# A change to a kernel

A Trainium2 kernel in raw Bass. Each change is traced through the code before it is run; then its result is given, and at the end why.

## The inputs

From the reference program:

~~~python
D_MODEL = 1024
BATCH = 1
SEQ = 256
DEPTH = 2
N_MIXERS = 2
N_CONV = (DEPTH + 1) // 2
N_ATTN = DEPTH // 2
CONV_WIDTH = 31
N_HEADS = 8
HEAD_DIM = D_MODEL // (2 * N_HEADS)
V_DIM = 2 * HEAD_DIM
Q_BLOCK = 128
NUM_BUCKETS = 32
MAX_EXACT = NUM_BUCKETS // 2
MAX_DISTANCE = 128
D_FF = int(math.ceil(8 * D_MODEL / 3 / 256) * 256)
PLE_DIM = 256
EPS = 1e-6
DEPTH_2 = 1
CHUNK = 64
SGU_BLOCK = 128
D_A = 1024
A_GROUPS = 8
A_GROUP_DIM = D_A // A_GROUPS
D_B = 1024
POOL_WINDOWS = (2, 4, 8, 16)
B_GROUPS = len(POOL_WINDOWS)
B_GROUP_DIM = D_B // B_GROUPS
D_C = 1024
CONV_WIDTH_2 = 3
N_BRANCH = 3
SPLIT_SIZES = (D_A, D_A, D_A, D_B, D_B, D_C, D_C, D_C, D_C, N_BRANCH * D_MODEL)
N_IN = sum(SPLIT_SIZES)
SPLIT_OFFSETS = tuple(int(o) for o in np.cumsum(SPLIT_SIZES)[:-1])
RMS_EPS = 1e-6
LN_EPS = 1e-5
_drawn_inputs = setup_inputs
def setup_inputs(seed=0):
    out = dict(first_inputs(seed))
    for name, value in second_inputs(seed + 1).items():
        if name != "x":
            out[name + "_2"] = value
    return out
def setup_inputs(seed=0):
    import zlib
    import numpy as np
    out = dict(_drawn_inputs(seed))
    spreads = {}
    factors = {'conv_b_pw1': 3.064,
     'conv_ln_b': 3.394,
     'attn_q_norm_g': 2.681,
     'attn_k_norm_g': 2.743,
     'attn_lambda_k2': 4.135,
     'ple_norm_g': 5.14,
     'sgu_ln_g_2': 8.0,
     'sgu_ln_b_2': 48.807,
     'sgu_b_2': 8.0,
     'pool_b_2': 8.0,
     'pool_scale_2': 3.62,
     'conv_b_2': 50.073,
     'attn_lambda_k1': 2.856}
    for name, (base, spread) in spreads.items():
        noise = np.random.default_rng([zlib.crc32(name.encode()), seed]).standard_normal(out[name].shape)
        drawn = base * np.exp(spread * noise) if base else spread * noise
        out[name] = __import__('jax').numpy.asarray(drawn.astype(out[name].dtype))
    for name, factor in factors.items():
        out[name] = (out[name] * factor).astype(out[name].dtype)
    return out
~~~

## The kernel

This version passes the check below. Parts that the changes do not touch are left out, as marked.

~~~python
import math
from contextlib import ExitStack
import numpy as np
import concourse.bass as bass
from concourse import mybir
F32 = mybir.dt.float32
F32R = mybir.dt.float32r
I32 = mybir.dt.int32
ALU = mybir.AluOpType
ACT = mybir.ActivationFunctionType
AX = mybir.AxisListType.X
P = 128
SEQ, D = 256, 1024
TT = SEQ // P
KB = D // P
# ... lines 16 to 18 left out
HEADS = 8
HD = 64
NBUCKET = 32
EPS = 1e-6
LN_EPS_2 = 1e-5
LAMBDA_INIT = 0.8 - 0.6 * math.exp(-0.3)
NEG = -1e30
WINDOWS = (2, 4, 8, 16)
HALF = 2048
# ... lines 28 to 33 stand in the diff
          ("wout", 4)]
G, NPIECE = {}, 0
for _name, _n in STREAM:
    G[_name] = NPIECE
# ... lines 38 to 50 left out
POOL_LO = (*range(2, 11), G["ffn0"] + 34, G["ffn1"] + 34)
PW_AT = {f: q for q, f in enumerate(PW_ORDER)}
# ... lines 53 to 58 stand in the diff
        def sb(name, shape, dt=F32):
            return ctx.enter_context(nc.sbuf_tensor(name, shape, dt))
# ... lines 61 to 66 left out
        x_hi = sb("x_hi", [P, KB, SEQ], F32R)
        x_lo = sb("x_lo", [P, KB, SEQ], F32R)
        z_hi = sb("z_hi", [P, KB, SEQ], F32R)
        z_lo = sb("z_lo", [P, KB, SEQ], F32R)
# ... lines 71 to 73 left out
        st = sb("st", [P, 96])
        st2 = sb("st2", [P, 64])
# ... lines 76 to 79 left out
        bias_row = sb("bias_row", [HEADS, 384])
# ... lines 81 to 104 left out
        row_b2 = view(8432, D)
        p_t0 = view(9456, 2, SEQ)
# ... lines 107 to 122 left out
        qk_v, qk_tmp = view(7168, 16), view(7184, 16)
# ... lines 124 to 160 left out
        def S(name):
            if name not in ev:
                ev[name] = sem(name)
            return ev[name]
# ... lines 165 to 169 left out
        def col(name, i=0, n=1):
            return prm[:, PCOL[name] + i:PCOL[name] + i + n]
# ... lines 172 to 176 left out
        def _(sp):
            for t in range(TT):
                sp.dma_start(h[:, t, :], x_tok[t * P:(t + 1) * P, :]).then_inc(S(f"ld_h{t}"), 16)
# ... lines 180 to 185 stand in the diff
                sp.dma_start(out[t * P:(t + 1) * P, :], av[:, t, :]).then_inc(S("stored"), 16)
            sp.wait_ge(S("stored"), 16 * TT)
        def bcast(src, i, n=1):
            return bass.AP(src.tensor, i * D, [[0, P], [D, n], [1, D]]) if n > 1 else \
                bass.AP(src.tensor, i * D, [[0, P], [1, D]])
        @block.tensor
        def _(pe):
# ... lines 193 to 198 left out
            def end(key, b, ins, piece=None, release=None):
                if release is None:
                    frees[b] += 1
                    release = (bank_free[b], frees[b])
# ... lines 203 to 214 left out
            def tok(ap, k, t):
                return ap[:, k, t * P:(t + 1) * P]
# ... lines 217 to 223 stand in the diff
                    for t in range(TT):
                        b = t
                        if ready:
                            ready(a, t)
# ... lines 228 to 233 stand in the diff
                        if a == 1:
                            end((key, t), b, ins, g0 + 1 if t == 1 else None, release(t) if release else None)
                        elif t == 1:
                            ins.then_inc(w_used, 1)
                        for step in hooks.get((a, t), ()):
                            step()
                    if a == 0 and between:
                        between()
            def transpose_job(key, src, wait, gain, direct=False):
# ... lines 243 to 254 left out
            def h_release(m, n):
                return lambda t: (S("h_done"), 4 * m + 2 * n + t + 1)
            def h_job(m, n, t):
                transpose_job((m, n, t), h[:, t, n * 512:(n + 1) * 512], (S("h_done"), 4 * m + 2 * n + t + 1), True,
                              m in DIRECT)
            def h_jobs(m, n):
                for t in range(TT):
                    h_job(m, n, t)
            def ready_from(m):
                def ready(a, t):
# ... lines 265 to 280 left out
            def feature_piece(key, g, b, release=None, ready=None):
                lo_ready(pe, g)
                begin(b)
                for c in range(2):
                    for k in range(KB):
                        if ready and c == 0 and k % 4 == 0:
                            ready(k // 4)
                        w = slice(k * 256 + c * P, k * 256 + (c + 1) * P)
                        ins = mm3(banks[b][:, c * SEQ:(c + 1) * SEQ], w_hi[:, g % SPLIT, w], w_lo[:, g % SPLIT, w],
# ... lines 290 to 296 stand in the diff
                    n = job_no[("hid", layer, i)] = len(job_no)
                    b = 2 + n % 2
# ... lines 299 to 332 left out
                for i in range(GU):
                    token_chunk(("gu", layer, i), g0 + gu_at(i), x_hi, x_lo, ready=ready_from(m) if i == 0 else None,
                                release=lambda t: (S("hidden"), 2 * (GU * layer + i) + t + 1),
                                between=(lambda: hidden_job(i - 1)) if i else None,
                                hooks=later(m, 1) if i == 0 else {})
# ... lines 338 to 340 left out
            def ple(layer, m):
                g0 = G[f"ple{layer}"]
# ... lines 343 to 361 left out
            def pw1(f):
                q = PW_AT[f]
                feature_piece(("pw1", f), G["pw1"] + q, (0, 1, 4, 7)[q % 4], (S("u"), q + 1),
                              ready=(lambda n: wait_job(("x", n, 0), ("x", n, 1))) if q == 0 else None)
# ... lines 366 to 375 left out
            def mean_of(f, first=False, last=False):
                if first:
                    begin(0)
                if f < CONV_PE:
                    pe.wait_ge(S("conv"), f + 1)
                else:
                    pe.wait_ge(S("conv_pe"), f - CONV_PE + 1)
# ... lines 383 to 400 stand in the diff
            for f in range(KB):
                pe.wait_ge(S("y_sq"), f // 2 + 1)
                ins = pe.matmul(banks[7][:, 0:SEQ], inv_d, sq[:, f, :], start=f == 0, stop=f == KB - 1)
# ... lines 404 to 412 stand in the diff
            def logits(hd):
                def go():
# ... lines 415 to 422 left out
            def group_logits(hd):
                def go():
                    hg = hd // 4
                    wait_job(("qk", hg, 0, 0), ("qk", hg, 0, 1), ("qk", hg, 1, 0), ("qk", hg, 1, 1))
# ... lines 427 to 461 left out
            token_chunk(("q", 1), g + 4, x_hi, x_lo,
                        hooks={(0, 1): [qk_jobs(0, 0)], (1, 0): [qk_jobs(0, 1)], (1, 1): [group_logits(0), logits(1)]})
            token_chunk(("k", 1), g + 6, x_hi, x_lo,
                        hooks={(0, 0): [logits(2)], (0, 1): [weights(0)], (1, 0): [logits(3)]})
            token_chunk(("v", 0), g + 8, x_hi, x_lo, release=lambda t: (S("v_copied"), t + 1),
                        hooks={(0, 0): [weights(1)], (0, 1): [qk_jobs(1, 0)], (1, 0): [weights(2)]})
            token_chunk(("v", 1), g + 10, x_hi, x_lo, release=lambda t: (S("v_copied"), t + 3),
                        hooks={(0, 0): [qk_jobs(1, 1)], (0, 1): [group_logits(4), logits(5)],
# ... lines 470 to 482 left out
            for name in ("av", "au"):
                for n in range(2):
                    token_chunk((name, n), G[name] + 2 * n, x_hi, x_lo,
                                ready=ready_from(5) if name == "av" and n == 0 else None,
                                hooks=later(5, 1) if name == "av" and n == 0 else {})
# ... lines 488 to 555 left out
            for n in range(2):
                token_chunk(("wb", n), G["wb"] + 2 * n, z_hi, z_lo, ready=job_ready("yb") if n == 0 else None,
                            hooks={(0, 0): [y_jobs("yb", au, 1)]} if n == 0 else {})
# ... lines 559 to 568 left out
            for n in range(2):
                token_chunk(("wout", n), G["wout"] + 2 * n, x_hi, x_lo, ready=job_ready("merged") if n == 0 else None,
                            hooks={(0, 0): [y_jobs("merged", merged, 1)]} if n == 0 else {},
                            release=h_release(6, n))
        def take(eng, key):
            s, v, b, _ = filled[key]
            eng.wait_ge(s, v)
            return banks[b], bank_free[b]
# ... lines 577 to 579 left out
        def _(pool):
            n = [0]
            def link(ins):
                n[0] += 1
                ins.then_inc(pool_step, 1)
                pool.wait_ge(pool_step, n[0])
# ... lines 586 to 598 left out
            pool.tensor_tensor(st2[:, 48:50], st2[:, 60:62], st2[:, 56:58], ALU.pow).then_inc(S("x_r"), 1)
            def build_taps(i):
                at = PCOL["dw_q"] + ROUNDS * QUADS * i
                pool.tensor_tensor(taps_of[:, i, :, :, :].rearrange("p q j c -> p (q j) c"),
                                   lanes.unsqueeze(1).to_broadcast([P, ROUNDS * QUADS, LANE]),
                                   prm[:, at:at + ROUNDS * QUADS].unsqueeze(2).to_broadcast([P, ROUNDS * QUADS, LANE]),
                                   ALU.mult).then_inc(S("taps_built"), 1)
            def low(g):
                pool.wait_ge(hi_done, g + 1)
                pool.tensor_tensor(w_lo[:, g % SPLIT, :], raw[:, g % RAW, :], w_hi[:, g % SPLIT, :].bitcast(F32),
                                   ALU.subtract).then_inc(S("lo_pool"), 1)
# ... lines 610 to 639 stand in the diff
            pool.dma_start(sgu_t, sgu_w).then_inc(S("ld_sgu"), 16)
            low(G["ffn1"] + 34)
            pool.wait_ge(S("ld_sgu"), 32)
# ... lines 643 to 647 left out
            pool.dma_start(pool_row, bcast(rows, 3, 2)).then_inc(S("ld_pool"), 16)
# ... lines 649 to 651 left out
            pool.dma_start(final_row, bcast(rows, 5)).then_inc(S("ld_final"), 16)
            for t in range(TT):
# ... lines 654 to 656 left out
                pool.tensor_tensor(st2[:, 12 + t:13 + t], st2[:, 58 + t:59 + t], st2[:, 56:57], ALU.pow).then_inc(S("out_r"), 1)
        @block.scalar
        def _(act):
            fed = [0]
            def feed(to):
                while fed[0] <= min(to, NPIECE - 1):
                    g = fed[0]
                    act.wait_ge(raw_loaded[g % RAW], 16 * (g // RAW + 1))
                    if g >= SPLIT:
                        act.wait_ge(w_used, g - SPLIT + 1)
                    act.activation(w_hi[:, g % SPLIT, :], raw[:, g % RAW, :], ACT.Copy).then_inc(hi_done, 1)
                    fed[0] += 1
            def ahead(g):
                feed(g + SPLIT - 1)
            tables = [0]
            def table(func):
                c = 10 + tables[0]
                tables[0] += 1
                act.activation(st[:, c:c + 1], ident[:, 0:1], func)
            def split_hi(key, dst, k0, w):
                freed(act, ("tr",) + key)
                src = stage[:, job_no[key] % 2, :].rearrange("p (k c) -> p k c", k=4)
                act.activation(dst[:, k0:k0 + 4, w], src, ACT.Copy).then_inc(S("t_hi"), 1)
# ... lines 680 to 692 stand in the diff
                    if 4 * m + 2 * n >= 2:
                        act.wait_ge(S("h_ss"), 4 * m + 2 * n + t - 1)
                    act.activation((junk if m < 6 else junk_f)[:, t * 512:(t + 1) * 512], h[:, t, n * 512:(n + 1) * 512],
                                   ACT.Square, accum_out=st[:, 4 * (m % 2) + 2 * n + t:4 * (m % 2) + 2 * n + t + 1]) \
                       .then_inc(S("h_ss"), 1)
            def plain_hi(key, dst, k0, w):
                bank, _ = take(act, ("tr",) + key)
                src = bank[:, :].rearrange("p (k c) -> p k c", k=4)
                act.activation(dst[:, k0:k0 + 4, w], src, ACT.Copy).then_inc(S("t_hi"), 1)
            def ffn(layer, m, gname):
                g0 = G[f"ffn{layer}"]
                def hidden_hi(i):
                    bank, _ = take(act, ("tr", "hid", layer, i))
                    k0 = (2 * i) % KB
                    act.activation(z_hi[:, k0:k0 + 2, :], bank[:, :].rearrange("p (k s) -> p k s", k=2),
                                   ACT.Copy).then_inc(S("t_hi"), 1)
                for i in range(GU):
# ... lines 710 to 716 left out
                    for t in range(TT):
                        bank, _ = take(act, (("gu", layer, i), t))
                        if i:
                            act.wait_ge(S("hidden"), 2 * (GU * layer + i - 1) + t + 1)
                        act.activation(silu_t[:, t, :], bank[:, 0:256], ACT.Silu,
                                       scale=st2[:, 2 * m + t:2 * m + t + 1]).then_inc(S("silu"), 1)
                        if i == 0 and t == 0:
                            ahead(g + 1)
                    if i >= 2 and i % 2 == 0:
                        ahead(g0 + down_at(i // 2 - 1))
# ... lines 727 to 736 stand in the diff
                g0 = G[f"ple{layer}"]
                for n in range(2):
                    ahead(g0 + 2 * n)
# ... lines 740 to 743 left out
                    for t in range(TT):
# ... lines 745 to 749 left out
                        act.activation(gate_t[:, t, :], bank[:, :], ACT.Sigmoid,
                                       scale=st2[:, 2 * m + t:2 * m + t + 1]).then_inc(free, 1)
                h_stats(m + 1, 1)
                h_split(m + 1, 1)
            def p_split(layer):
                act.wait_ge(S(f"ld_p{layer}"), 16)
                act.activation(z_hi[:, KB - 2:KB, :], p_t1[:, :, :] if layer else p_t0, ACT.Copy).then_inc(S("p_hi"), 1)
            def proj_copy(layer):
                for t in range(TT):
                    for n in range(2):
                        bank, free = take(act, ("proj", layer, t, n))
                        act.activation(pp[:, t, n * 512:(n + 1) * 512], bank[:, :], ACT.Copy).then_inc(free, 1)
# ... lines 762 to 768 left out
            act.activation(x_s[:, 0, :], h[:, 0, :], ACT.Copy, scale=st2[:, 48:49]).then_inc(S("x_scaled"), 1)
            act.dma_start(p_t0, p_feat[0]).then_inc(S("ld_p0"), 16)
            act.dma_start(p_t1[:, :, :], p_feat[1]).then_inc(S("ld_p1"), 16)
            feed(0)
# ... lines 773 to 778 stand in the diff
                if q >= 2:
                    act.wait_ge(S("u"), q - 1)
                act.activation(sig[:, q % 2, :], bank[:, SEQ:2 * SEQ], ACT.Sigmoid, bias=col("b_g", f)).then_inc(S("sig"), 1)
            def conv_out(f):
                bank, _ = take(act, ("conv", f))
                act.activation(y[:, f, :], bank[:, 0:SEQ], ACT.Identity, bias=col("dw_b", f)).then_inc(S("conv_pe"), 1)
            act.wait_ge(S("consts"), 4)
            def store(f):
                act.wait_ge(S("u"), PW_AT[f] + 1)
                act.dma_start(u_scr[f - CONV_PE], u_pad[:, slot[f], :]).then_inc(S("u_out"), 16)
            def spread(f):
                i = f - CONV_PE
                act.wait_ge(S("u_out"), 16 * (i + 1))
                if i >= 3:
                    take(act, ("conv", f - 3))
                for t0 in range(4):
                    act.dma_start(u_rows[i % 3][t0 * LANE:(t0 + 1) * LANE, :, :],
                                  bass.AP(u_scr.tensor, i * P * PADDED + t0, [[PADDED, LANE], [LANE * PADDED, QUADS], [1, SPREAD]])) \
                       .then_inc(S(f"ld_u{i % 3}"), 16)
# ... lines 798 to 827 stand in the diff
                act.wait_ge(S("centred"), f + 1)
                act.activation(sq[:, 2 * f:2 * f + 2, :], y[:, 2 * f:2 * f + 2, :], ACT.Square).then_inc(S("y_sq"), 1)
            for t, n_ in ((0, 0), (0, 1)):
                bank, free = take(act, ("proj", 0, t, n_))
                act.activation(pp[:, t, n_ * 512:(n_ + 1) * 512], bank[:, :], ACT.Copy).then_inc(free, 1)
            for f in range(KB):
                act.wait_ge(S("scaled"), f // 2 + 1)
                act.activation(v_f[:, f, :], y[:, f, :], ACT.Silu, scale=col("ln_g", f), bias=col("ln_b", f)) \
                   .then_inc(S("v_act"), 1)
                if f % 2:
                    if f == KB - 1:
# ... lines 839 to 844 stand in the diff
            ahead(G["pw2"] + 2)
            ahead(G["pw2"] + 3)
# ... lines 847 to 851 left out
            ple(0, 1)
            ahead(G["qkv"])
# ... lines 854 to 860 stand in the diff
            def qk_evac(hg, i):
                for t in range(TT):
                    bank, free = take(act, (("qk"[i], hg), t))
                    if hg:
                        freed(act, ("tr", "qk", 0, i, t))
                    act.activation(qk_t[:, i, t, :], bank[:, :], ACT.Copy, scale=st2[:, 4 + t:5 + t]).then_inc(free, 1)
                for t in range(TT):
                    freed(act, (("qk"[i], hg), t))
                    if 2 * hg + i:
                        act.wait_ge(S("qk_ss"), 4 * hg + 2 * i + t - 1)
                    act.activation(sq_t[:, t, :], qk_t[:, i, t, :], ACT.Square).then_inc(S("qk_sq"), 1)
            def qk_features(hg, i):
                for t in range(TT):
# ... lines 874 to 876 left out
                    act.activation((q_f, k_f)[i][:, :, t * P:(t + 1) * P],
                                   bank[:, :].rearrange("p (j s) -> p j s", j=4), ACT.Copy,
                                   scale=st[:, 92 + i:93 + i]).then_inc(free, 1)
# ... lines 880 to 886 left out
            def weights(hd):
                bank, free = take(act, ("tr", "w", hd))
                act.activation(w_f[hd], bank[:, 0:384], ACT.Copy).then_inc(S("w_copied"), 1)
# ... lines 890 to 894 left out
            def o_squares(pair):
                freed(act, ("pv", pair))
                for j in range(4):
                    t, hd, n_ = j // 2, 2 * pair + j % 2, 4 * pair + j
                    if n_ >= 2:
                        act.wait_ge(S("o_ss"), n_ - 1)
                    act.activation(sq_o[:, j % 2, :], oo[:, t, hd * P:(hd + 1) * P], ACT.Square,
                                   accum_out=st[:, 48 + 8 * (hd // 4) + 4 * t + hd % 4:
                                                49 + 8 * (hd // 4) + 4 * t + hd % 4]).then_inc(S("o_ss"), 1)
            def o_hi(n):
                for t in range(TT):
# ... lines 906 to 912 stand in the diff
            feed(g + 6)
            qk_features(0, 0)
            feed(g + 7)
            qk_features(0, 1)
            qk_evac(1, 0)
            feed(g + 8)
# ... lines 919 to 982 left out
            for n in range(2):
# ... lines 984 to 988 left out
                for t in range(TT):
                    bank, free = take(act, (("ga", n), t))
                    act.activation(gate[:, t, n * 512:(n + 1) * 512], bank[:, :], ACT.Sigmoid,
                                   scale=st2[:, 10 + t:11 + t]).then_inc(free, 1)
# ... lines 993 to 1058 left out
        def _(dve):
            fed = [0]
            n = [0]
            def link(ins):
                n[0] += 1
                ins.then_inc(dve_step, 1)
                dve.wait_ge(dve_step, n[0])
            def feed(to):
                while fed[0] <= min(to, NPIECE - 1):
                    g = fed[0]
                    fed[0] += 1
                    if g in POOL_LO:
                        continue
                    dve.wait_ge(hi_done, g + 1)
                    dve.tensor_tensor(w_lo[:, g % SPLIT, :], raw[:, g % RAW, :], w_hi[:, g % SPLIT, :].bitcast(F32),
                                      ALU.subtract).then_inc(lo_done, 1)
            def ahead(g):
                feed(g + SPLIT - 1)
            def rsqrt(src, v, yy, tmp, scale, eps, done, fill={}):
                if not isinstance(src, list):
                    src, v, yy, tmp = [src], [v], [yy], [tmp]
                ts, tt, stt = dve.tensor_scalar, dve.tensor_tensor, dve.scalar_tensor_tensor
                steps = [lambda i: ts(v[i], src[i], scale, eps, ALU.mult, ALU.add),
                         lambda i: ts(yy[i].bitcast(I32), v[i].bitcast(I32), 1, None, ALU.logical_shift_right),
                         lambda i: ts(yy[i].bitcast(I32), yy[i].bitcast(I32), -1.0, float(0x5F3759DF), ALU.mult, ALU.add)]
                steps += [lambda i: tt(tmp[i], yy[i], yy[i], ALU.mult),
                          lambda i: stt(out=tmp[i], in0=v[i], scalar=-0.5, in1=tmp[i], op0=ALU.mult, op1=ALU.mult),
                          lambda i: stt(out=yy[i], in0=tmp[i], scalar=1.5, in1=yy[i], op0=ALU.add, op1=ALU.mult)] * 3
                at = [0] * len(src)
                for j, step in enumerate(steps):
                    for i in range(len(src)):
                        if j:
                            dve.wait_ge(dve_step, at[i])
                        ins = step(i)
                        if j == len(steps) - 1 and i == len(src) - 1:
                            ins.then_inc(done, 1)
                        else:
                            n[0] += 1
                            at[i] = n[0]
                            ins.then_inc(dve_step, 1)
                    if j in fill:
                        fill[j]()
                if len(src) > 1:
                    dve.wait_ge(dve_step, n[0])
# ... lines 1103 to 1113 left out
            def split_lo(key, hi, lo, k0, w):
                s = job_no[key] % 2
                hi_count[0] += 1
                split_count[0] += 1
                stage_read[s] = split_count[0]
                dve.wait_ge(S("t_hi"), hi_count[0])
                dve.tensor_tensor(lo[:, k0:k0 + 4, w], stage[:, s, :].rearrange("p (k c) -> p k c", k=4),
                                  hi[:, k0:k0 + 4, w].bitcast(F32), ALU.subtract).then_inc(S("x_split"), 1)
            def scaled_lo(m, n, t, gname):
# ... lines 1123 to 1125 left out
                dve.wait_ge(S("t_hi"), hi_count[0])
                for k in range(4):
                    w = slice(t * P, (t + 1) * P)
                    ins = dve.scalar_tensor_tensor(out=x_lo[:, 4 * n + k, w], in0=bank[:, k * P:(k + 1) * P],
                                                   scalar=col(gname, 4 * n + k), in1=x_hi[:, 4 * n + k, w].bitcast(F32),
                                                   op0=ALU.mult, op1=ALU.subtract)
                ins.then_inc(S("x_split"), 1)
# ... lines 1133 to 1139 stand in the diff
                c = 4 * (m % 2)
                link(dve.tensor_tensor(st[:, 8:10], st[:, c:c + 2], st[:, c + 2:c + 4], ALU.add))
                c = slice(2 * m, 2 * m + 2)
                rsqrt(st[:, 8:10], st2[:, 60:62], st2[:, c], st2[:, 62:64], 1.0 / D, EPS, S("r_done"),
                      fill)
            def h_split_factor(m, gname):
                h_factor(m, {9: lambda: h_split(m, 1, gname)})
            def plain_lo(key, hi, lo, k0, w):
                bank, free = take(dve, ("tr",) + key)
                hi_count[0] += 1
                dve.wait_ge(S("t_hi"), hi_count[0])
                dve.tensor_tensor(lo[:, k0:k0 + 4, w], bank[:, :].rearrange("p (k c) -> p k c", k=4),
                                  hi[:, k0:k0 + 4, w].bitcast(F32), ALU.subtract).then_inc(free, 1)
            def ffn(layer, m, gname):
                g0 = G[f"ffn{layer}"]
# ... lines 1155 to 1162 left out
                for i in range(GU):
# ... lines 1164 to 1176 left out
                    if i >= 2 and i % 2 == 0:
                        ahead(g0 + down_at(i // 2 - 1))
                        ahead(g0 + down_at(i // 2 - 1) + 1)
                hidden_lo(GU - 1)
                ahead(g0 + 32)
                add_h(("ffn", layer, 0, 0), 0, 0)
                add_h(("ffn", layer, 0, 1), 0, 1)
                scaled_lo(m + 1, 0, 0, gname)
# ... lines 1185 to 1190 stand in the diff
            def add_h(key, n, t):
                bank, free = take(dve, key)
                hs = h[:, t, n * 512:(n + 1) * 512]
                dve.tensor_tensor(hs, hs, bank[:, :], ALU.add).then_inc(S("h_done"), 1)
            def ple(layer, m, gname):
                g0 = G[f"ple{layer}"]
# ... lines 1197 to 1210 left out
            def p_split(layer):
                dve.wait_ge(S("p_hi"), layer + 1)
                dve.tensor_tensor(z_lo[:, KB - 2:KB, :], p_t1[:, :, :] if layer else p_t0, z_hi[:, KB - 2:KB, :].bitcast(F32),
                                  ALU.subtract).then_inc(S("p_split"), 1)
# ... lines 1215 to 1219 left out
            dve.tensor_scalar(x_s[:, 1, :], h[:, 1, :], st2[:, 49:50], None, ALU.mult).then_inc(S("x_scaled_1"), 1)
# ... lines 1221 to 1231 left out
            def gated(f):
                q = PW_AT[f]
                bank, free = take(dve, ("pw1", f))
                dve.wait_ge(S("sig"), q + 1)
                if f == CONV_PE + 3:
                    dve.wait_ge(S("u_out"), 16)
                dve.scalar_tensor_tensor(out=u_pad[:, slot[f], TAPS - 1:TAPS - 1 + SEQ], in0=bank[:, 0:SEQ], scalar=col("b_a", f),
                                         in1=sig[:, q % 2, :], op0=ALU.add, op1=ALU.mult).then_inc(S("u"), 1)
            def taps_on_vector(f, side):
                last = [0, 0]
                dve.wait_ge(S("u"), PW_AT[f] + 1)
                if f:
                    dve.wait_ge(S("conv"), f)
                sums = (banks[6][:, 0:SEQ], banks[6][:, SEQ:2 * SEQ])
                for tap in range(TAPS):
                    if tap in side:
                        side[tap]()
                    c, shifted, w = tap % 2, u_pad[:, slot[f], tap:tap + SEQ], col("dw_w", f * TAPS + tap)
                    if tap == 0:
                        ins = dve.tensor_scalar(sums[0], shifted, w, col("dw_b", f), ALU.mult, ALU.add)
                    elif tap == 1:
                        ins = dve.tensor_scalar(sums[1], shifted, w, None, ALU.mult)
                    else:
                        dve.wait_ge(dve_step, last[c])
                        ins = dve.scalar_tensor_tensor(out=y_odd[:, f % 2, :] if tap == TAPS - 2 else sums[c], in0=shifted, scalar=w, in1=sums[c],
                                                       op0=ALU.mult, op1=ALU.add)
                    n[0] += 1
                    ins.then_inc(dve_step, 1)
                    last[c] = n[0]
                dve.wait_ge(dve_step, n[0])
                dve.tensor_tensor(y[:, f, :], sums[0], y_odd[:, f % 2, :], ALU.add).then_inc(S("conv"), 1)
            bank, free = take(dve, "bias")
            dve.tensor_copy(bias_row[:, 0:SEQ], bank[0:HEADS, 0:SEQ]).then_inc(free, 1)
            freed(dve, "bias")
# ... lines 1266 to 1275 stand in the diff
            for i in range(4):
                k = slice(2 * i, 2 * i + 2)
                dve.tensor_tensor(y[:, k, :], y[:, k, :], bank[:, 0:SEQ].unsqueeze(1).to_broadcast([P, 2, SEQ]),
                                  ALU.subtract).then_inc(S("centred"), 1)
            feed(9)
# ... lines 1281 to 1289 left out
            def v_split(i):
# ... lines 1291 to 1293 left out
                dve.tensor_tensor(z_lo[:, k, :], v_f[:, k, :], z_hi[:, k, :].bitcast(F32), ALU.subtract) \
                   .then_inc(S("v_split"), 1)
# ... lines 1296 to 1298 left out
            v_split(0)
            scaled(3)
# ... lines 1301 to 1311 stand in the diff
            for t in range(TT):
                add_h((("pw2", 1), t), 1, t)
            ahead(G["pw2"] + 3)
# ... lines 1315 to 1318 left out
            dve.tensor_reduce(st[:, 88:90], lam_t[:, 0:4:2, :], AX, ALU.add).then_inc(S("lam_sum"), 1)
            dve.tensor_scalar(st[:, 92:93], col("q_g"), HD ** -0.5, None, ALU.mult).then_inc(S("attn_small"), 1)
            dve.tensor_scalar(st[:, 93:94], col("k_g"), 1.0, None, ALU.mult).then_inc(S("attn_small"), 1)
            dve.tensor_scalar(st[:, 95:96], col("sub_g"), 1.0 - LAMBDA_INIT, None, ALU.mult).then_inc(S("attn_small"), 1)
            ple(0, 1, "attn_g")
            ahead(G["qkv"])
            dve.wait_ge(S("lam_exp"), 1)
            link(dve.tensor_tensor(st[:, 94:95], st[:, 91:92], st[:, 90:91], ALU.subtract))
# ... lines 1327 to 1338 stand in the diff
                dve.wait_ge(S("qk_r"), 2 * hg + i + 1)
                for t in range(TT):
                    v = qk_t[:, i, t, :].rearrange("p (g d) -> p g d", d=HD)
                    c = 16 + 16 * i + 8 * t
                    dve.tensor_tensor(v, v, st2[:, c:c + 8].unsqueeze(2).to_broadcast([P, 8, HD]), ALU.mult) \
                       .then_inc(S("qk_normed"), 1)
            def masked(hd):
# ... lines 1346 to 1348 left out
                for c in range(2):
                    bank, _ = take(dve, ("lg", hd, c))
# ... lines 1351 to 1354 left out
            def mix(hd):
# ... lines 1356 to 1364 left out
                dve.scalar_tensor_tensor(out=wt[:, p, SEQ:384], in0=v[:, 2 * SEQ + P:768],
                                         scalar=st2[:, 52 + 2 * p:53 + 2 * p], in1=v[:, 2 * SEQ:2 * SEQ + P],
                                         op0=ALU.mult, op1=ALU.add).then_inc(S("w_mix"), 1)
            def o_evac(pair):
                bank, free = take(dve, ("pv", pair))
                dve.tensor_tensor(oo[:, :, 2 * pair * P:(2 * pair + 2) * P].rearrange("p t (h d) -> p t h d", h=2),
                                  bank[:, :].rearrange("p (t h d) -> p t h d", t=TT, h=2),
# ... lines 1372 to 1380 stand in the diff
                    f = st2[:, 16 + 8 * n_ + 4 * t:20 + 8 * n_ + 4 * t]
                    dve.tensor_tensor(v, v, f.unsqueeze(2).to_broadcast([P, 4, P]), ALU.mult).then_inc(S("o_normed"), 1)
            def o_split(n_):
                for t in range(TT):
                    bank, free = take(dve, ("tr", "o", n_, t))
                    hi_count[0] += 1
                    dve.wait_ge(S("t_hi"), hi_count[0])
                    k, c = slice(4 * n_, 4 * n_ + 4), slice(t * P, (t + 1) * P)
                    dve.scalar_tensor_tensor(out=z_lo[:, k, c], in0=bank[:, :].rearrange("p (k c) -> p k c", k=4),
# ... lines 1390 to 1396 stand in the diff
            dve.wait_ge(S("ld_toep"), 32)
            masked(0)
            masked(1)
# ... lines 1400 to 1411 stand in the diff
            masked(4)
            masked(5)
# ... lines 1414 to 1430 left out
            ahead(G["wo"] + 1)
            for t in range(TT):
# ... lines 1433 to 1441 stand in the diff
            ahead(G["av"] + 3)
            for n_ in range(2):
                for t in range(TT):
                    freed(dve, (("av", n_), t))
            link(dve.tensor_tensor(st[:, 20:22], st[:, 16:20:2], st[:, 17:20:2], ALU.add))
            dve.tensor_scalar(st[:, 20:22], st[:, 20:22], -1.0 / D, None, ALU.mult).then_inc(S("v_mean"), 1)
# ... lines 1448 to 1468 left out
            for n_ in range(2):
                for t in range(TT):
                    bank, free = take(dve, ("mixed", t, n_))
                    freed(dve, (("au", n_), t))
                    for j in range(4):
                        gi = 4 * n_ + j
                        c = slice(gi * P, (gi + 1) * P)
                        ins = dve.scalar_tensor_tensor(out=au[:, t, c], in0=bank[:, j * P:(j + 1) * P],
# ... lines 1477 to 1619 left out
    pw1 = a["conv_w_pw1"][0]
# ... lines 1621 to 1626 left out
        g0 = G[f"ffn{l}"]
# ... lines 1628 to 1633 left out
    qkv = a["attn_w_qkv"][0]
# ... lines 1635 to 1692 left out
    toep = nc.dram_tensor("toep", (HEADS, P, 384), F32).ap()
# ... lines 1694 to 1698 left out
~~~

## The check

Each version is built for the chip and then run in the instruction-level simulator with its race detector on. The run must end, and the outputs must be finite and agree with the reference within bounds. A version can fail by a data race, a semaphore race, a deadlock, NaN or inf, wrong values, a read of memory that it has not written, or a refusal by the build. The simulator fills memory that was never written with NaN and refuses most reads of bytes that still belong to an earlier tile.

## Change 1, to the kernel above

~~~diff
--- before.py
+++ after.py
@@ -28,6 +28,7 @@
 RAW, SPLIT = 4, 3
 GU = DFF // 256
 DIRECT = (1, 4)
+BY_TILE = (2, 5)
 STREAM = [("pw1", 8), ("proj0", 1), ("pw2", 4), ("ffn0", 33), ("ple0", 4), ("qkv", 12), ("proj1", 1),
           ("wo", 4), ("ffn1", 33), ("ple1", 4), ("av", 4), ("au", 4), ("az", 4), ("ga", 4), ("wa", 4),
           ("bp", 4), ("bz", 4), ("poolw", 1), ("gb", 4), ("wb", 4), ("cc", 16), ("gc", 4), ("wc", 4),
@@ -53,6 +54,7 @@
 PADDED = 288
 LANE, QUADS, ROUNDS = 32, 4, 8
 SPREAD = 4 * (ROUNDS - 1) + SEQ
+HELD_PIECE = 13
 def build(nc, ws, x_tok, p_feat, par, rows, lam_rows, rel, onehot, sgu_w, pool_m, toep, u_scr, out):
     ctx = ExitStack()
     with ctx:
@@ -180,6 +182,8 @@
             for g in range(NPIECE):
                 if g >= RAW:
                     lo_ready(sp, g - RAW)
+                if g == HELD_PIECE:
+                    sp.wait_ge(S("ld_u0"), 128)
                 sp.dma_start(raw[:, g % RAW, :], ws[g]).then_inc(raw_loaded[g % RAW], 16)
             for t in range(TT):
                 sp.wait_ge(S(f"out_ready_{t}"), 1)
@@ -217,7 +221,7 @@
             def wait_job(*keys):
                 for key in keys:
                     pe.wait_ge(*jobs[key])
-            def token_chunk(key, g0, a_hi, a_lo, ready=None, between=None, release=None, hooks={}):
+            def token_chunk(key, g0, a_hi, a_lo, ready=None, between=None, release=None, hooks={}, each=None):
                 for a in range(2):
                     lo_ready(pe, g0 + a)
                     s = (g0 + a) % SPLIT
@@ -228,6 +232,8 @@
                         if a == 0:
                             begin(b)
                         for k in range(4):
+                            if each and t == 0:
+                                each(4 * a + k)
                             c = slice(k * 512, (k + 1) * 512)
                             ins = mm3(banks[b][:, :], tok(a_hi, 4 * a + k, t), tok(a_lo, 4 * a + k, t),
                                       w_hi[:, s, c], w_lo[:, s, c], a == 0 and k == 0, a == 1 and k == 3)
@@ -290,7 +296,9 @@
                                   x_hi[:, k, :], x_lo[:, k, :], k == 0, k == KB - 1)
                 end(key, b, ins, g, release)
             def later(m, n):
-                return {(0, t): [lambda t=t: h_job(m, n, t)] for t in range(TT)}
+                if m in DIRECT or m in BY_TILE:
+                    return {(0, t): [lambda t=t: h_job(m, n, t)] for t in range(TT)}
+                return {(0, 0): [lambda: h_jobs(m, n)]}
             def ffn(layer, m):
                 g0 = G[f"ffn{layer}"]
                 def hidden_job(i):
@@ -383,18 +391,17 @@
                 ins = pe.matmul(banks[0][:, 0:SEQ], inv_d, y[:, f, :], start=first, stop=last)
                 if last:
                     end("mean", 0, ins, release=(S("centred"), 4))
-            for f in (0, 4, 1, 5):
+            for f in (0, 4, 1, 5, 2, 6):
                 pw1(f)
             conv_taps(4)
-            for f in (2, 6):
-                pw1(f)
+            pw1(3)
+            pw1(7)
             conv_taps(5)
-            for f in (3, 7):
-                pw1(f)
             conv_taps(6)
-            for f in (0, 4, 1, 5, 2, 6):
+            for f in (0, 4, 1, 5, 2):
                 mean_of(f, first=f == 0)
             conv_taps(7)
+            mean_of(6)
             mean_of(3)
             mean_of(7, last=True)
             begin(7)
@@ -404,9 +411,10 @@
             end("var", 7, ins, release=(S("y_r"), 1))
             projection(0, G["proj0"], (1, 4, 5, 6))
             keep_warm(32, 7)
-            def z_ready(a, t):
-                pe.wait_ge(S("v_split"), 2 * a + 2)
-            token_chunk(("pw2", 0), G["pw2"], z_hi, z_lo, ready=z_ready, release=h_release(0, 0))
+            def z_ready(k):
+                if k % 2 == 0:
+                    pe.wait_ge(S("v_split"), k // 2 + 1)
+            token_chunk(("pw2", 0), G["pw2"], z_hi, z_lo, each=z_ready, release=h_release(0, 0))
             token_chunk(("pw2", 1), G["pw2"] + 2, z_hi, z_lo, between=lambda: h_jobs(0, 0), release=h_release(0, 1))
             ffn(0, 0)
             ple(0, 1)
@@ -610,30 +618,40 @@
             pool.wait_ge(S("ld_par"), 16)
             pool.wait_ge(S("lanes"), 1)
             build_taps(0)
-            low(2)
-            low(3)
             build_taps(1)
-            low(4)
+            for g in range(2, 6):
+                low(g)
+            pool.wait_ge(S("p_hi"), 1)
+            pool.tensor_tensor(z_lo[:, KB - 2:KB, :], p_t0, z_hi[:, KB - 2:KB, :].bitcast(F32), ALU.subtract) \
+                .then_inc(S("p_split"), 1)
+            pool.dma_start(row_b2, bcast(rows, 0)).then_inc(S("ld_b2"), 16)
+            low(6)
             build_taps(2)
-            low(5)
+            low(7)
             build_taps(3)
-            for g in range(6, 11):
+            for g in range(8, 11):
                 low(g)
-            pool.dma_start(row_b2, bcast(rows, 0)).then_inc(S("ld_b2"), 16)
-            pool.wait_ge(S("bias_row"), 2)
-            pool.dma_start(toep, bias_row[:, :].unsqueeze(1).to_broadcast([HEADS, P, 384])).then_inc(S("toep_out"), 16)
             pool.wait_ge(S("ld_b2"), 16)
-            pool.wait_ge(S("v_split"), 4)
+            pool.wait_ge(S("x_scaled_1"), 1)
+            pool.wait_ge(S("x_scaled"), 1)
             for n_ in range(2):
                 for t in range(TT):
                     c = slice(n_ * 512, (n_ + 1) * 512)
                     pool.tensor_tensor(h[:, t, c], h[:, t, c], row_b2[:, c], ALU.add).then_inc(S("h_biased"), 1)
+            pool.wait_ge(S("bias_row"), 2)
+            pool.wait_ge(S("ld_u0"), 128)
+            pool.dma_start(toep, bias_row[:, :].unsqueeze(1).to_broadcast([HEADS, P, 384])).then_inc(S("toep_out"), 16)
             pool.wait_ge(S("h_done"), 4)
             pool.wait_ge(S("toep_out"), 16)
             pool.dma_start(toep_t[:, :, 0:SEQ], bass.AP(toep.tensor, P - 1, [[383, P], [P * 384, HEADS], [1, SEQ]])) \
                 .then_inc(S("ld_toep"), 16)
             pool.dma_start(toep_t[:, :, SEQ:384], bass.AP(toep.tensor, 2 * P - 1, [[383, P], [P * 384, HEADS], [1, P]])) \
                 .then_inc(S("ld_toep"), 16)
+            for n_ in range(2):
+                pool.wait_ge(S("o_ss"), 8 * n_ + 8)
+                c = slice(16 + 8 * n_, 24 + 8 * n_)
+                link(pool.tensor_scalar(st2[:, c], st[:, 48 + 8 * n_:56 + 8 * n_], 1.0 / P, EPS, ALU.mult, ALU.add))
+                pool.tensor_tensor(st2[:, c], st2[:, c], st2[:, 56:57].to_broadcast([P, 8]), ALU.pow).then_inc(S("o_r"), 1)
             low(G["ffn0"] + 34)
             pool.wait_ge(S("h_done"), 16)
             pool.dma_start(ln_row, bcast(rows, 1, 2)).then_inc(S("ld_sgu"), 16)
@@ -680,13 +698,12 @@
             def h_split(m, n):
                 for t in range(TT):
                     split_hi((m, n, t), x_hi, 4 * n, slice(t * P, (t + 1) * P))
-            def scaled_hi(m, n, gname):
-                for t in range(TT):
-                    bank, _ = take(act, ("tr", m, n, t))
-                    for k in range(4):
-                        ins = act.activation(x_hi[:, 4 * n + k, t * P:(t + 1) * P], bank[:, k * P:(k + 1) * P], ACT.Copy,
-                                             scale=col(gname, 4 * n + k))
-                    ins.then_inc(S("t_hi"), 1)
+            def scaled_hi(m, n, t, gname):
+                bank, _ = take(act, ("tr", m, n, t))
+                for k in range(4):
+                    ins = act.activation(x_hi[:, 4 * n + k, t * P:(t + 1) * P], bank[:, k * P:(k + 1) * P], ACT.Copy,
+                                         scale=col(gname, 4 * n + k))
+                ins.then_inc(S("t_hi"), 1)
             def h_stats(m, n):
                 for t in range(TT):
                     act.wait_ge(S("h_done"), 4 * m + 2 * n + t + 1)
@@ -727,10 +744,13 @@
                         ahead(g0 + down_at(i // 2 - 1) + 1)
                 hidden_hi(GU - 1)
                 ahead(g0 + 32)
-                scaled_hi(m + 1, 0, gname)
+                scaled_hi(m + 1, 0, 0, gname)
+                scaled_hi(m + 1, 0, 1, gname)
+                feed(g0 + 35)
                 h_stats(m + 1, 0)
+                scaled_hi(m + 1, 1, 0, gname)
                 h_stats(m + 1, 1)
-                scaled_hi(m + 1, 1, gname)
+                scaled_hi(m + 1, 1, 1, gname)
                 table(ACT.Sigmoid)
             gates = [0]
             def ple(layer, m):
@@ -773,6 +793,7 @@
             h_split("x", 0)
             h_split("x", 1)
             feed(2)
+            table(ACT.Sigmoid)
             def sigmoid(f):
                 q = PW_AT[f]
                 bank, _ = take(act, ("pw1", f))
@@ -798,30 +819,30 @@
             sigmoid(0)
             feed(3)
             sigmoid(4)
+            store(4)
             feed(4)
-            store(4)
+            spread(4)
             p_split(0)
-            spread(4)
             sigmoid(1)
             feed(5)
             sigmoid(5)
+            store(5)
             feed(6)
-            store(5)
-            conv_out(4)
             spread(5)
             sigmoid(2)
             feed(7)
             sigmoid(6)
+            store(6)
             feed(8)
-            store(6)
-            conv_out(5)
             spread(6)
+            conv_out(4)
             sigmoid(3)
             feed(9)
             sigmoid(7)
             store(7)
             feed(10)
             spread(7)
+            conv_out(5)
             conv_out(6)
             conv_out(7)
             for f in range(4):
@@ -839,6 +860,7 @@
                         take(act, ("proj", 0, 1, 1))
                     act.wait_ge(S("v_act"), f + 1)
                     act.activation(z_hi[:, f - 1:f + 1, :], v_f[:, f - 1:f + 1, :], ACT.Copy).then_inc(S("v_hi"), 1)
+            feed(G["pw2"] + 2)
             for t, n_ in ((1, 0), (1, 1)):
                 bank, free = take(act, ("proj", 0, t, n_))
                 act.activation(pp[:, t, n_ * 512:(n_ + 1) * 512], bank[:, :], ACT.Copy).then_inc(free, 1)
@@ -854,7 +876,6 @@
             act.wait_ge(S("lam_sum"), 1)
             act.activation(st[:, 90:92], st[:, 88:90], ACT.Exp).then_inc(S("lam_exp"), 1)
             p_split(1)
-            feed(G["qkv"] + 3)
             act.wait_ge(S("r_done"), 3)
             act.wait_ge(S("attn_small"), 3)
             g = G["qkv"]
@@ -906,7 +927,6 @@
                     bank, _ = take(act, ("tr", "o", n, t))
                     act.activation(z_hi[:, 4 * n:4 * n + 4, t * P:(t + 1) * P], bank[:, :].rearrange("p (k c) -> p k c", k=4),
                                    ACT.Copy, scale=st[:, 95:96]).then_inc(S("t_hi"), 1)
-            feed(g + 3)
             qk_evac(0, 0)
             feed(g + 5)
             qk_evac(0, 1)
@@ -1133,7 +1153,9 @@
             def h_split(m, n, gname):
                 for t in range(TT):
                     gain_block((m, n, t), col(gname, 4 * n, 4))
-                for t in range(TT):
+                    if n and m in BY_TILE:
+                        split_lo((m, n, t), x_hi, x_lo, 4 * n, slice(t * P, (t + 1) * P))
+                for t in range(0 if n and m in BY_TILE else TT):
                     split_lo((m, n, t), x_hi, x_lo, 4 * n, slice(t * P, (t + 1) * P))
             def h_factor(m, fill={}):
                 dve.wait_ge(S("h_ss"), 4 * m + 4)
@@ -1185,6 +1207,7 @@
                 add_h(("ffn", layer, 1, 0), 1, 0)
                 scaled_lo(m + 1, 0, 1, gname)
                 add_h(("ffn", layer, 1, 1), 1, 1)
+                feed(g0 + 35)
                 scaled_lo(m + 1, 1, 0, gname)
                 scaled_lo(m + 1, 1, 1, gname)
                 h_factor(m + 1)
@@ -1266,10 +1289,10 @@
             dve.tensor_scalar(bias_row[:, 0:1], bias_row[:, 0:1], 1.0, None, ALU.mult).then_inc(S("bias_row"), 1)
             dve.memset(bias_row[:, SEQ:384], NEG).then_inc(S("bias_row"), 1)
             gated(0)
-            taps_on_vector(0, {12: lambda: gated(4), 20: lambda: p_split(0), 26: lambda: gated(1)})
-            taps_on_vector(1, {6: lambda: gated(5), 30: lambda: gated(2)})
-            taps_on_vector(2, {12: lambda: gated(6), 30: lambda: gated(3)})
-            taps_on_vector(3, {13: lambda: gated(7)})
+            taps_on_vector(0, {13: lambda: gated(4), 27: lambda: gated(1)})
+            taps_on_vector(1, {6: lambda: gated(5), 20: lambda: gated(2)})
+            taps_on_vector(2, {2: lambda: gated(6), 25: lambda: gated(3)})
+            taps_on_vector(3, {6: lambda: gated(7)})
             bank, free = take(dve, "mean")
             dve.wait_ge(S("conv_pe"), KB - CONV_PE)
             dve.wait_ge(S("conv"), CONV_PE)
@@ -1301,11 +1324,10 @@
             v_split(1)
             v_split(2)
             v_split(3)
-            feed(G["pw2"] + 2)
+            ahead(G["pw2"] + 1)
             dve.wait_ge(S("h_biased"), 2)
-            add_h((("pw2", 0), 0), 0, 0)
-            feed(G["pw2"] + 3)
-            add_h((("pw2", 0), 1), 0, 1)
+            for t in range(TT):
+                add_h((("pw2", 0), t), 0, t)
             ahead(G["pw2"] + 2)
             h_split(0, 0, "ffn_g0")
             dve.wait_ge(S("h_biased"), 4)
@@ -1327,12 +1349,13 @@
             link(dve.tensor_scalar(st[:, 94:95], st[:, 94:95], -LAMBDA_INIT, None, ALU.add))
             p_split(1)
             g = G["qkv"]
-            def qk_norm(hg, i):
+            def qk_sums(hg, i):
                 for t in range(TT):
                     dve.wait_ge(S("qk_sq"), 4 * hg + 2 * i + t + 1)
                     c = 16 + 16 * i + 8 * t
                     dve.tensor_reduce(st[:, c:c + 8], sq_t[:, t, :].rearrange("p (g d) -> p g d", d=HD), AX, ALU.add) \
                        .then_inc(S("qk_ss"), 1)
+            def qk_norm(hg, i):
                 dve.wait_ge(S("qk_ss"), 4 * hg + 2 * i + 2)
                 c = 16 + 16 * i
                 rsqrt(st[:, c:c + 16], qk_v, st2[:, c:c + 16], qk_tmp, 1.0 / HD, EPS, S("qk_r"))
@@ -1372,9 +1395,6 @@
                                   rec[:, 2 * pair:2 * pair + 2, 0:4:2].rearrange("p h t -> p t h").unsqueeze(3)
                                   .to_broadcast([P, TT, 2, P]), ALU.mult).then_inc(free, 1)
             def o_norm(n_):
-                dve.wait_ge(S("o_ss"), 8 * n_ + 8)
-                c = slice(48 + 8 * n_, 56 + 8 * n_)
-                rsqrt(st[:, c], qk_v[:, 0:8], st2[:, 16 + 8 * n_:24 + 8 * n_], qk_tmp[:, 0:8], 1.0 / P, EPS, S("o_r"))
                 dve.wait_ge(S("o_r"), n_ + 1)
                 for t in range(TT):
                     v = oo[:, t, n_ * 512:(n_ + 1) * 512].rearrange("p (g d) -> p g d", d=P)
@@ -1390,7 +1410,10 @@
                                              scalar=st[:, 95:96], in1=z_hi[:, k, c].bitcast(F32), op0=ALU.mult,
                                              op1=ALU.subtract).then_inc(free, 1)
             feed(g + 4)
+            qk_sums(0, 0)
             qk_norm(0, 0)
+            feed(g + 5)
+            qk_sums(0, 1)
             feed(g + 6)
             qk_norm(0, 1)
             feed(g + 7)
@@ -1400,12 +1423,14 @@
             feed(g + 8)
             mix(0)
             masked(2)
+            qk_sums(1, 0)
             qk_norm(1, 0)
             mix(1)
             feed(g + 9)
             masked(3)
             mix(2)
             feed(g + 10)
+            qk_sums(1, 1)
             qk_norm(1, 1)
             feed(g + 11)
             mix(3)
@@ -1433,9 +1458,9 @@
                 add_h((("wo", 0), t), 0, t)
             ahead(G["wo"] + 2)
             h_split(3, 0, "ffn_g1")
+            for t in range(TT):
+                add_h((("wo", 1), t), 1, t)
             ahead(G["wo"] + 3)
-            for t in range(TT):
-                add_h((("wo", 1), t), 1, t)
             h_split_factor(3, "ffn_g1")
             ffn(1, 3, "ple_g1")
             ple(1, 4, "norm_g2")
~~~

### Trace

1. The hunks, in order.
 - Constants: `BY_TILE = (2, 5)` and `HELD_PIECE = 13`.
 - Sync: before loading piece 13, a wait on `ld_u0` at 128.
 - Tensor: `token_chunk` gains `each`; `later` groups its h jobs; the order of `pw1`, `conv_taps` and `mean_of` changes; `z_ready` waits on `v_split` per pair of k.
 - Pool: `build_taps`/`low` order; the z_lo split of p_t0 (`p_split`); the `row_b2` load and the h bias add move earlier; the toep store moves later; a new loop over `o_ss` writes `st2[:,16:32]` and increments `o_r`, ahead of `low(G["ffn0"] + 34)`.
 - Scalar: `scaled_hi` per tile, `feed(g0 + 35)`, a Sigmoid table touch, conv and store order, `feed(G["pw2"] + 2)`, and two removed qkv feeds.
 - Vector: `h_split` by tile, `feed(g0 + 35)`, shifted side jobs, `qk_sums` split from `qk_norm`, the rsqrt of `o_norm` removed, and feed/add_h order around pw2 and wo.

2. Piece 13. Can Sync stall for ever at `sp.wait_ge(S("ld_u0"), 128)`? `spread` issues 4 DMAs of 16 to `ld_u{i % 3}`. f=4 (i=0) and f=7 (i=3) both use `ld_u0`, 64 each, so 128 is the full total. Before `spread(7)` Scalar runs `feed(10)`, which needs raw piece 10 and `w_used` 8. Pieces up to 12 are loaded without the new wait. `spread(7)` also takes ("conv",4), which Tensor issues after pw1 of 0,4,1,5,2,6 and before pw1(3). No edge leads back to piece 13. This closes.

3. pw1 order. q runs 0..7 on banks (0,1,4,7). q=4 (f=2) reuses bank 0 with release `u` 1, and q=5 reuses bank 1 with `u` 2. `gated(0)` and `gated(4)` (tap 13 of filter 0) supply these. q=6 needs `u` 3 from `gated(1)` at tap 27, and q=7 needs `u` 4 from `gated(5)`. Neither depends on conv_taps(5). `taps_on_vector(1)` needs only u 3. No cycle here.

4. Pool start. `low(2)` to `low(5)` need hi_done up to 6; Scalar's `feed(5)` comes after `p_split(0)` and `sigmoid(1)`, both reachable. The wait on `p_hi` at 1 then passes. The new split reads p_t0 and z_hi, both ordered by `p_hi`, since Scalar waited for `ld_p0` before writing z_hi. It increments `p_split` once, replacing the Vector call that was removed. Vector's `p_split(1)` comes after adds that depend on pw2, which Tensor issues after projection 0, so the two increments cannot swap. `low(6)` needs `feed(6)`, issued after `sigmoid(5)`. `build_taps(2)` is needed first by conv_taps(6). This closes.

5. Bias add into h. Could it overtake readers of raw h? The visible readers are `x_s[:, 0, :]` (Scalar, `x_scaled`) and `x_s[:, 1, :]` (Vector, `x_scaled_1`), and Pool waits on both. Vector's add_h still waits on `h_biased` 2 and 4. What else `view(8432, D)` overlays lies in lines left out, so nothing is concluded about it.

6. pw2. `each` at t=0 waits v_split for k=0,2,4,6 as 1,2,3,4; `v_split(0..3)` supplies four. t=1 follows on the same queue. Vector's `ahead(G["pw2"] + 1)` is feed(12), needing hi_done 13. Scalar's feed of 12 needs w_used 10, that is piece 9 used, and that release does not wait for add_h. Closed.

7. Does `feed(g0 + 35)` in ffn(0) stall? Piece numbers: pw1 0-7, proj0 8, pw2 9-12, ffn0 13-45, ple0 46-49, qkv 50-61. g0+35 = 48. Scalar needs w_used 46 (piece 45, the last of ffn0) and raw 48, which needs lo of 44. Vector skips piece 47 because `POOL_LO` holds `G["ffn0"] + 34` = 47, then needs hi_done 49. Scalar's following h_stats is not needed for piece 45. No cycle.

8. The new Pool loop, first trip. Sources: `st[:, 48:56]`, eight accumulators of o_squares pairs 0 and 1. `o_ss` 8 covers 4*pair+j = 0..7, all with hd//4 = 0. Destination `st2[:, 16:24]` matches the later read `16 + 8 * n_ + 4 * t`. The first op is linked before the pow. All operands are SBUF, legal for GPSIMD; the Trainium skill's "GPSIMD Engine Reference" asks for a semaphore wait only when a different core's partitions are read, and the link waits anyway.

9. Could Pool overwrite st2[16:24] while the last qk multiply reads it? `mix(3)` follows `qk_norm(1, 1)` on Vector. Pair 1 needs head 3's weights, then the PV matmul, then o_evac and o_squares. So `o_ss` 8 is downstream of those multiplies. The data side is sound.

10. Where does the loop stand in Pool's program? The order is: toep loads; `pool.wait_ge(S("o_ss"), 8)`; `pool.wait_ge(S("o_ss"), 16)` on the second trip; then `low(G["ffn0"] + 34)`. What is that piece? By step 7 it is 47, the second piece of ple0, which precedes qkv in STREAM. Its low half is written only by this Pool call: Vector's feed does `if g in POOL_LO: continue`.

11. Who needs piece 47's low half before `o_ss` can rise? Tensor calls `ple(0, 1)` before the qkv chunks, and `token_chunk` does `lo_ready(pe, g0 + a)`; the body of ple is left out, but its Scalar side walks `ahead(g0 + 2 * n)` over these four pieces. Independently, Sync does `lo_ready(sp, g - RAW)` before each load: for g=51 it waits on lo of 47. So qkv piece 51 and everything after it never load.

12. Can `o_ss` reach 8 without pieces 51 and up? o_squares(0) needs pv(0), which needs v from `g + 8` = 58 onward. Pieces 58 to 61 are behind piece 51. So `o_ss` stays at 0. Cycle: Pool waits for `o_ss` 8; that needs piece 58; Sync waits for lo of 47; `low(47)` sits behind Pool's wait. Pool executes in program order, so no schedule opens it. The next old wait, `h_done` 16 (after wo), came after `low(47)`, which is why the earlier order was open.

13. Does a left-out line supply low(47) elsewhere? The Pool lines shown between the bias adds and the loop are complete, and the printed `low(8..10)` and `low(47)` fit a counter in ascending POOL_LO order (2..10, 47, then ffn1+34). Nothing earlier issues 47.

14. Remaining changes. `qk_sums(0, 1)` waits on qk_sq, produced by `qk_evac(0, 1)` after Scalar's `feed(g + 5)`; w_used is incremented by Tensor alone. `h_split` by tile for m 2 and 5 is matched by `later` still issuing per tile there. The wo order lets add_h precede `ahead(G["wo"] + 3)`. None is reached before the stall in a way that changes it.

15. Weighing: the new GPSIMD loop placed before `low(47)` closes a cycle through Sync's ring and ple0, on every schedule. The only earlier candidate is the unseen overlay of row_b2, for which no printed line shows a conflict. The forecast is a hang at ple0, layer 0.

Verdict before the run: it deadlocks (chance of passing: 3 in 100).

### Result

The version deadlocked.

~~~text
DeadlockException: Deadlock detected!
simulate(): machine quiescent with 15 timeline(s) still parked — deadlock:
  Core 0: PL waits for ACT, ACT waits for PE, PE waits for PL.
  Core 0: PL is stuck at I-6417 (TensorScalarPtr, kernel.py:653): o_ss (Sem169) is 0 and must be >= 8. ACT I-7065 (Activation, kernel.py:922) would add 1, but comes 130 instructions after I-6865, where ACT is stuck; 15 more instructions would add t
~~~

## Trying a fix

Steps 10 to 12 found this fault. PL at I-6417, line 653, is the new loop's first operation, waiting for `o_ss` 8. PE lacks `low(47)` behind it; ACT at I-6865 cannot reach I-7065. The low half must come before the loop.

~~~diff
--- before.py
+++ after.py
@@ -648,4 +648,5 @@
             pool.dma_start(toep_t[:, :, SEQ:384], bass.AP(toep.tensor, 2 * P - 1, [[383, P], [P * 384, HEADS], [1, P]])) \
                 .then_inc(S("ld_toep"), 16)
+            low(G["ffn0"] + 34)
             for n_ in range(2):
                 pool.wait_ge(S("o_ss"), 8 * n_ + 8)
@@ -653,5 +654,4 @@
                 link(pool.tensor_scalar(st2[:, c], st[:, 48 + 8 * n_:56 + 8 * n_], 1.0 / P, EPS, ALU.mult, ALU.add))
                 pool.tensor_tensor(st2[:, c], st2[:, c], st2[:, 56:57].to_broadcast([P, 8]), ALU.pow).then_inc(S("o_r"), 1)
-            low(G["ffn0"] + 34)
             pool.wait_ge(S("h_done"), 16)
             pool.dma_start(ln_row, bcast(rows, 1, 2)).then_inc(S("ld_sgu"), 16)
~~~

`low(47)` now waits only for `hi_done` 48, after the toep loads and `h_done` 4, as in the passing version. Piece 51 can then load and `o_ss` can reach 8 and 16. The loop still precedes `h_done` 16, which needs the attention output. No memory or count changes. The main risk is a race or wrong value in the later attention code, hidden by the stall or resting on left-out lines. Chance of passing: 84 in 100.

The patched version passed the check.

The run confirms that the order of the loop and `low(G["ffn0"] + 34)` was the fault, and that no second failure stood behind it in this check; the patched version was not run on a chip. The patch cures the cycle and gives up no part of the change: the loop stays on Pool. Taking piece 47 out of `POOL_LO` and deleting Pool's call `low(G["ffn0"] + 34)` would likely serve too, if the left-out `lo_ready` follows that tuple. Vector would then make that low half.

## Why change 1 failed

The deciding rule comes from the code: an engine that runs in program order must not place a wait ahead of work that the wait's own producer needs. Before the change, `low(G["ffn0"] + 34)` followed the toep loads directly, and Vector computed the factor itself in `o_norm`. A chip would hang as well: the Trainium skill's "Debugging Trainium Hangs" lists unsatisfiable semaphore waits as a usual cause.

The trace in hindsight. The deciding steps, 10 to 12, hold. Step 12 closes the cycle through Sync and piece 58. That block is real in the code, but the message names PE waiting for PL. That fits the ple0 need that step 11 raised, although the printed part of the message does not name the semaphore or the piece on which PE waits.

Step 3 is false in "`taps_on_vector(1)` needs only u 3": it also runs `dve.wait_ge(S("conv"), f)` with f = 1, and its side calls take pw1 banks and wait on `sig`.

Step 3's bank order, step 5's overlay and step 11's ple body rested on left-out lines. The pass of the patched version shows that none of the changes weighed in steps 2 to 9 makes the simulator's check fail, though it does not make each sentence there true.

To carry over. When a wait is added to an engine that runs in program order, or moved earlier on it, list what that engine does after the wait, and check that none of it is needed before the awaited semaphore can reach its count. Here the list had to include the low halves of the streamed weight pieces.
